# A change to a kernel

A Trainium2 kernel in Tile. Each change is traced through the code before it is run; then its result is given, and at the end why.

## The inputs

From the reference program:

~~~python
D_MODEL = 1024
BATCH = 1
SEQ = 1024
DEPTH = 1
GRID_W = 64
CTX_LEN = 256
MLSTM_HEADS = 4
MLSTM_DH = 128
MLSTM_W = MLSTM_HEADS * MLSTM_DH
MLSTM_CHUNK = 64
QK_CONV = 3
N_GATES = 4 * MLSTM_HEADS
ATTN_HEADS = 8
KV_HEADS = 2
ATTN_DH = 64
ATTN_W = ATTN_HEADS * ATTN_DH
KV_W = KV_HEADS * ATTN_DH
GQA_GROUP = ATTN_HEADS // KV_HEADS
WINDOW = 128
ATTN_BLOCK = 128
ROPE_BASE = 10000.0
ROPE_AXIS_PAIRS = ATTN_DH // 4
MIX_W = MLSTM_W + ATTN_W
IN_SPLITS = (2 * MLSTM_W, 3 * MLSTM_W, 4 * MLSTM_W, 4 * MLSTM_W + N_GATES,
             4 * MLSTM_W + N_GATES + ATTN_W, 4 * MLSTM_W + N_GATES + ATTN_W + KV_W)
IN_COLS = 4 * MLSTM_W + N_GATES + ATTN_W + 2 * KV_W
D_FF = 2816
FFN_CONV = 3
EPS = 1e-6
POOL_WINDOWS = (2, 4, 8, 16)
POOL_GROUP = D_MODEL // 8
POOL_WIDTH = len(POOL_WINDOWS) * POOL_GROUP
DIL_PAIRS = ((128, 1), (512, 4), (2048, 16))
DIL_HEADS_PER_GROUP = 4
DIL_HEADS = len(DIL_PAIRS) * DIL_HEADS_PER_GROUP
DIL_HEAD_DIM = 64
REL_BUCKETS = 32
def setup_inputs(seed=0):
    out = dict(first_inputs(seed))
    for name, value in second_inputs(seed + 1).items():
        if name != "x":
            out[name + "_2"] = value
    return out
def setup_inputs(seed=0):
    import zlib
    import numpy as np
    out = dict(_drawn_inputs(seed))
    spreads = {}
    factors = {'ctx': 2.746,
     'norm_mix': 8.0,
     'norm_ffn': 7.132,
     'qk_conv_b': 64.0,
     'mlstm_norm': 8.0,
     'attn_sink': 8.0,
     'ffn_conv_b': 8.0,
     'attn_norm_g_2': 4.157,
     'pool_scale_2': 6.547,
     's5_a_re_2': 64.0,
     's5_a_im_2': 28.352,
     's5_log_dt_2': 30.144,
     's5_b_re_2': 40.448,
     's5_b_im_2': 39.688,
     's5_c_re_2': 40.776,
     's5_c_im_2': 39.776,
     'ffn_norm_g_2': 13.094,
     'final_norm_g_2': 8.019,
     'rel_bias_2': 3.092}
    for name, (base, spread) in spreads.items():
        noise = np.random.default_rng([zlib.crc32(name.encode()), seed]).standard_normal(out[name].shape)
        drawn = base * np.exp(spread * noise) if base else spread * noise
        out[name] = jnp.asarray(drawn.astype(out[name].dtype))
    for name, factor in factors.items():
        out[name] = (out[name] * factor).astype(out[name].dtype)
    return out
~~~

## The kernel

This version passes the check below. Parts that the changes do not touch are left out, as marked.

~~~python
import math
from contextlib import ExitStack
import numpy as np
import concourse.bass as bass
import concourse.tile as tile
from concourse import mybir
F32 = mybir.dt.float32
F32R = mybir.dt.float32r
BF16 = mybir.dt.bfloat16
AF = mybir.ActivationFunctionType
ALU = mybir.AluOpType
AX = mybir.AxisListType
PSUM = bass.MemoryType.PSUM
DRAM = bass.MemoryType.DRAM
P = 128
D = 1024
T = 1024
KC = D // P
SLOT = 8 * 129
NCTX = 256
# ... lines 21 to 70 left out
    cos = np.zeros((P, T), np.float32)
    sin = np.zeros((P, T), np.float32)
    for p in range(P):
        d = p % 64
        ax, half, i = d // 32, (d % 32) // 16, d % 16
        ang = ((r if ax == 0 else c) * inv[i]).astype(np.float32)
        cos[p] = np.cos(ang)
        sin[p] = np.sin(ang) * (-1.0 if half == 0 else 1.0)
# ... lines 79 to 106 left out
def layout(i):
    A = {}
# ... lines 109 to 116 left out
    W = 512
    o = 0
    qm, km, vm, om = (w_in[:, j * W : (j + 1) * W] for j in range(4))
# ... lines 120 to 122 left out
    qa = w_in[:, o : o + 512]
    o += 512
    ka = w_in[:, o : o + 128]
    va = w_in[:, o + 128 : o + 256]
    A["w_tm"] = np.ascontiguousarray(np.concatenate([vm, va, gates], 1).reshape(KC, P, 656))
    perm = [h for j in range(4) for h in (j, j + 4)]
    qa = qa.reshape(D, 8, 64)[:, perm].reshape(D, 512)
    A["w_fm1"] = fm(np.concatenate([km, qm, om, qa, ka], 1))
    A["gate_b"] = np.ascontiguousarray(i["gate_b"].reshape(1, 16))
    cw = i["qk_conv_w"][0]
# ... lines 133 to 214 left out
class Kern:
    def __init__(self, ctx, tc, A, OUT, dbg):
        self.ctx, self.tc, self.nc, self.A, self.OUT, self.dbg = ctx, tc, tc.nc, A, OUT, dbg
        self.n = 0
# ... lines 219 to 225 stand in the diff
        self.dp = pool("dp", 1, space=DRAM)
    def nm(self, s):
        self.n += 1
        return f"{s}_{self.n}"
    def big(self, name="t", dt=F32):
        return self.slot(name, dt)[:, 0:T]
    def slot(self, name="t", dt=F32):
        return self.s4.tile([P, SLOT], dt, tag="s4", name=self.nm(name))
    def small(self, w, name="c", bufs=None):
        return self.sm.tile([P, w], F32, tag=f"sm{w}", name=self.nm(name), bufs=bufs or 4)
    def pmm(self):
        return self.mm.tile([P, T], F32, tag="mm", name=self.nm("mm"))
    def pax(self, w=512):
        return self.ax.tile([P, w], F32, tag="ax", name=self.nm("ax"))
    def c(self, name):
        o, w = CONST_W[name]
        return self.const[:, o : o + w]
    def smc(self, name, j):
        o, w = SM[name]
        return self.smalls[:, o + j : o + j + 1]
    def setup(self):
        nc, cp, A = self.nc, self.cp, self.A
# ... lines 248 to 254 left out
        self.identb = cp.tile([P, P], BF16, name="identb")
        nc.vector.tensor_copy(self.identb, self.c("ident"))
    def load_w(self, src, kw):
        nc = self.nc
        w = self.wp.tile([P, kw], F32, tag="w", name=self.nm("w"), bufs=3)
        nc.sync.dma_start(w, src)
        hi = self.wp.tile([P, kw], F32R, tag="wh", name=self.nm("wh"))
        lo = self.wp.tile([P, kw], F32R, tag="wl", name=self.nm("wl"))
        nc.scalar.activation(hi, w, AF.Copy)
        nc.vector.tensor_tensor(lo, w, hi.bitcast(F32), ALU.subtract)
        return hi, lo
    def gemm(self, hi, lo, targets, first=True, last=True, k0=0):
        nc = self.nc
        n = len(targets[0][1])
        for k in range(n):
            wh = hi[:, (k0 + k) * P : (k0 + k + 1) * P]
            wl = lo[:, (k0 + k) * P : (k0 + k + 1) * P]
            s = first and k == 0
            e = last and k == n - 1
            for ps, xh, xl in targets:
                nc.tensor.matmul(ps, lhsT=wh, rhs=xh[k], start=s, stop=False)
            for ps, xh, xl in targets:
                nc.tensor.matmul(ps, lhsT=wh, rhs=xl[k], start=False, stop=False)
            for ps, xh, xl in targets:
                nc.tensor.matmul(ps, lhsT=wl, rhs=xh[k], start=False, stop=e)
    def xtargets(self, ps, xh, xl):
        return [
            (ps[:, h * 512 : (h + 1) * 512], [t[:, h * 512 : (h + 1) * 512] for t in xh], [t[:, h * 512 : (h + 1) * 512] for t in xl])
            for h in range(2)
        ]
    def split(self, src, hi, lo, scale=None):
        nc = self.nc
        if scale is None:
            nc.scalar.activation(hi, src, AF.Copy)
            nc.vector.tensor_tensor(lo, src, hi.bitcast(F32), ALU.subtract)
        else:
            nc.scalar.activation(hi, src, AF.Copy, scale=scale)
            nc.vector.scalar_tensor_tensor(lo, src, scale, hi.bitcast(F32), ALU.mult, ALU.subtract)
# ... lines 293 to 301 left out
        for _ in range(3):
# ... lines 303 to 305 left out
    def sumsq(self, acc, x, first, g=None, w=T):
        nc = self.nc
        kw = {} if g is None else {"scale": g}
        if first:
            nc.scalar.activation(acc[:, :w], x, AF.Square, **kw)
        else:
            sq = self.big("sq")
            nc.scalar.activation(sq[:, :w], x, AF.Square, **kw)
            nc.vector.tensor_tensor(acc[:, :w], acc[:, :w], sq[:, :w], ALU.add)
# ... lines 315 to 317 left out
        ps = self.pax(2 * nb)
# ... lines 319 to 337 left out
    def rstd(self, acc, ntok):
        nc = self.nc
        nb = ntok // P
        v, y = self.small(nb, "v"), self.small(nb, "y")
        nc.vector.tensor_scalar(v, self.colsum(acc, ntok), 1.0 / D, EPS, ALU.mult, ALU.add)
        self.rsqrt(y, v, nb)
        return self.bcast(y, ntok)
# ... lines 345 to 356 left out
    def norm_split(self, x, r, g, s, hi, lo, w):
        nc = self.nc
        t = self.big("nt")
        nc.vector.tensor_tensor(t[:, :w], x, r, ALU.mult)
        h = self.big("nh")
        if s is None:
            nc.scalar.activation(h[:, :w], t[:, :w], AF.Copy, scale=g)
        else:
            nc.scalar.activation(h[:, :w], t[:, :w], AF.Identity, scale=g, bias=s)
        nc.scalar.activation(hi, h[:, :w], AF.Copy)
        nc.vector.tensor_tensor(lo, h[:, :w], hi.bitcast(F32), ALU.subtract)
# ... lines 368 to 380 stand in the diff
        nc.sync.dma_start(self.badaT, A["b_ada"])
        for a in (8, 32):
# ... lines 383 to 408 stand in the diff
            nc.sync.dma_start(
# ... lines 410 to 445 stand in the diff
        nc.vector.memset(G, 0.0)
        vx, va = [], []
        for b in range(5):
# ... lines 449 to 461 stand in the diff
            for b in range(10):
                ps = self.pax()
                pa = ps[:, :cw]
                for k in range(KC):
# ... lines 466 to 476 left out
                v = ep.tile([P, P], F32, tag="va", name=self.nm("va"), bufs=10)
# ... lines 478 to 480 left out
                for d, i in ((0, b), (1, ib)):
                    nc.vector.tensor_tensor(
                        G[:, :, d, i, :],
                        ps[:, 256 + 8 * d : 264 + 8 * d].rearrange("p (g h) -> p g h", g=2),
# ... lines 485 to 570 stand in the diff
            nc.sync.dma_start(t, A["xT"][m * P : (m + 1) * P, :])
            hi, lo = self.load_w(A["w_out"][m], D)
            ps = self.pmm()
            self.gemm(hi, lo, self.xtargets(ps, yh, yl))
            nc.vector.scalar_tensor_tensor(t, ps, self.adaT[:, 16 + m : 17 + m], t, ALU.mult, ALU.add)
            xs.append(t)
# ... lines 577 to 582 stand in the diff
        kx = [self.big("k0x"), self.big("k1x")]
        for v in range(2):
            nc.gpsimd.memset(kx[v], 0.0)
            nc.sync.dma_start(kx[v][64 * v : 64 * v + 64, :], kd[64 * v : 64 * v + 64, :])
        kc = (kc0, kc1)
        q = []
        for j in range(4):
# ... lines 590 to 599 stand in the diff
            W = nk * P
            tq = slice(n * P, (n + 1) * P)
            pv = self.pax()
            for v in range(2):
                mx, den = self.small(4, "mx"), self.small(4, "den")
                ss = []
                for j in range(4):
                    ps = self.pmm()
                    nc.tensor.matmul(ps[:, 0:256], lhsT=q[j][:, tq], rhs=kc[v], start=True, stop=True)
# ... lines 609 to 615 stand in the diff
                        mask = self.const[:, o : o + 768].rearrange("p (a c) -> p a c", a=2)[:, :, 0:256]
                        sw, pw = (t.rearrange("p (a c) -> p a c", a=2) for t in (sw, pw))
                    nc.vector.tensor_tensor_reduce(sw, pw, mask, 1.0, -3e38, ALU.add, ALU.max, mx[:, j : j + 1])
# ... lines 619 to 631 left out
                for k in range(nk):
# ... lines 633 to 635 left out
                    t = self.sm.tile([P, 512], F32, tag="it", name=self.nm("pt"), bufs=2)
                    if k % 2:
                        nc.vector.tensor_copy(t, pt)
                    else:
                        nc.scalar.activation(t, pt, AF.Copy)
# ... lines 641 to 649 stand in the diff
        nc.vector.scalar_tensor_tensor(y[:, 1:w], ps[:, 0 : w - 1], self.smc(wn + "0", j), y[:, 1:w], ALU.mult, ALU.add)
        nc.vector.scalar_tensor_tensor(y[:, 0 : w - 1], ps[:, 1:w], self.smc(wn + "2", j), y[:, 0 : w - 1], ALU.mult, ALU.add)
    def mlstm(self, ep, km, kc, qm, vx, so, G):
        nc = self.nc
        ID, ones = self.c("ident"), self.ones
        t128 = lambda n: ep.tile([P, P], F32, tag="t_" + n, name=self.nm(n))
# ... lines 656 to 658 left out
        e, lf = t128("br"), t128("lf")
# ... lines 660 to 666 left out
        b, cums = t128("b"), t128("cums")
# ... lines 668 to 688 left out
        pm = self.pax(64)
# ... lines 690 to 693 left out
        M = t128("M")
        nc.vector.tensor_tensor_scan(M, br, self.c("wmask")[:, 0:P], m0c, ALU.max, ALU.add)
        Mn = t128("Mn")
# ... lines 697 to 702 left out
        emt, wst, ast, m0b = t128("emt"), t128("wst"), t128("ast"), t128("m0b")
        nc.vector.tensor_tensor(emt, cums, q[:, 0:128], ALU.add)
        nc.scalar.activation(emt, emt, AF.Exp, scale=-1.0)
        nc.vector.tensor_copy(m0b, q[:, 128:256])
        nc.vector.tensor_tensor(wst, b, q[:, 256:384], ALU.subtract)
        nc.scalar.activation(wst, wst, AF.Exp)
# ... lines 709 to 727 stand in the diff
                nc.tensor.transpose(kT[n // 4][:, (n % 4) * P : (n % 4 + 1) * P], src, ID)
            kw = []
            for d in range(2):
                t = self.big("kw").rearrange("p (n e) -> p n e", n=8)
                tc_ = ep.tile([P, 2, P], F32, tag="kwc", name=self.nm("kwc"), bufs=2)
# ... lines 733 to 748 left out
            for d in range(2):
                S = self.slot("st").rearrange("p (n e) -> p n e", n=8)
                prev = None
                for i0 in range(0, 9, 3):
                    pp = self.pax()
# ... lines 754 to 757 left out
                    for i in range(i0, i0 + 3):
                        o = (i - i0) * 129
                        c = col(d, i, h)
                        if i == 0:
                            dst = ep.tile([P, 129], F32, tag="st0", name=self.nm("st0"), bufs=2)
                            nc.vector.tensor_copy(dst, pp[:, o : o + 129])
                        else:
                            dst = S[:, i - 1, :]
# ... lines 766 to 772 left out
            for half in range(2):
# ... lines 774 to 777 left out
                for d in range(2):
                    pd = self.pax()
                    for j in range(4):
                        c = col(d, blk(d, half * 4 + j + 2), h)
                        nc.tensor.matmul(
# ... lines 783 to 787 left out
                            skip_group_check=True,
                        )
                    it = self.sm.tile([P, 512], F32, tag="it", name=self.nm("it"), bufs=2)
                    dt = self.sm.tile([P, 512], F32, tag="dt", name=self.nm("dt"), bufs=2)
# ... lines 792 to 798 stand in the diff
                    sl = slice(half * 512, half * 512 + 512)
                    nc.vector.scalar_tensor_tensor(PT[d][:, sl], ps, sc, dt, ALU.mult, ALU.mult)
                    nc.vector.tensor_tensor(QI[d][:, sl], qm[h][:, sl], it, ALU.mult)
# ... lines 802 to 827 left out
                            nc.vector.scalar_tensor_tensor(t, o, r, t, ALU.mult, ALU.add)
# ... lines 829 to 835 stand in the diff
            nc.vector.tensor_reduce(out=v, in_=sq.rearrange("p (n e) -> p n e", n=8), op=ALU.add, axis=AX.X)
            nc.vector.tensor_scalar(v, v, 1.0 / 128, EPS, ALU.mult, ALU.add)
            y = self.small(8, "hy")
# ... lines 839 to 842 left out
            for half in range(2):
                pt = self.pax()
                for j in range(4):
                    n = half * 4 + j
# ... lines 847 to 857 stand in the diff
            for k in range(KC):
                self.sumsq(acc, xs[k], k == 0)
            r = self.rstd(acc, T)
            hh, hl = [], []
            for k in range(KC):
# ... lines 863 to 866 left out
            j0 = 0
            for pn in PIECES1:
                gh, gl = [], []
                for j in range(j0, j0 + pn):
# ... lines 871 to 874 left out
                    pv = self.pmm()
                    self.gemm(hi, lo, self.xtargets(pv, hh, hl))
                    y = tmp("y")
                    c = lambda i: cw[:, i * 22 + j : i * 22 + j + 1]
                    nc.scalar.activation(y, pa, AF.Identity, scale=c(1), bias=c(3))
                    nc.vector.scalar_tensor_tensor(y[:, 1:T], pa[:, 0 : T - 1], c(0), y[:, 1:T], ALU.mult, ALU.add)
# ... lines 881 to 887 stand in the diff
                for m in range(KC):
                    hi, lo = self.load_w(A["w_down"][m, :, j0 * P : (j0 + pn) * P], pn * P)
                    ps = self.pmm()
                    self.gemm(hi, lo, self.xtargets(ps, gh, gl))
                    nc.vector.scalar_tensor_tensor(xs[m], ps, self.adaT[:, 40 + m : 41 + m], xs[m], ALU.mult, ALU.add)
# ... lines 893 to 896 left out
    def block2_norm(self, xs):
        nc, A = self.nc, self.A
        acc, accg = self.big("acc"), self.big("accg")
# ... lines 900 to 905 left out
        self.xh, self.xl, self.xd = [], [], []
# ... lines 907 to 919 left out
    def tm_weights(self, src, cw):
        nc = self.nc
        wh, wl = [], []
        per = T // cw
# ... lines 924 to 938 left out
    def spill(self, name, t):
        d = self.dp.tile([P, T], F32, name=self.nm(name), tag=self.nm(name))
        self.nc.sync.dma_start(d, t)
        return d
    def stick(self):
        nc, tc, A = self.nc, self.tc, self.A
        out = []
        with tc.tile_pool(name="sb", bufs=1) as fp:
# ... lines 947 to 980 left out
            for h in range(4):
                q, k = qk[h]
                o = self.big("osb")
                for Q in range(2):
                    po = self.pax()
                    S = half("S")
# ... lines 987 to 1018 left out
    def dilated(self):
        nc, tc, A = self.nc, self.tc, self.A
        ID = self.c("ident")
        out = []
        with tc.tile_pool(name="dl", bufs=1) as fp:
# ... lines 1024 to 1031 left out
            for g, dil in enumerate((1, 4, 8)):
# ... lines 1033 to 1067 left out
                for m in range(4):
# ... lines 1069 to 1071 left out
                    pv = ps.rearrange("p (l s) -> p l s", s=dil)
# ... lines 1073 to 1088 left out
                nt = [self.big("num") for _ in range(2)]
                for n in range(8):
                    prev = n > 0 if g == 0 else (n % 2 == 1 if g == 1 else False)
# ... lines 1092 to 1098 stand in the diff
                        ps = self.pax()
                        for r in range(2):
# ... lines 1101 to 1111 left out
                    for c in range(c0, 256, P):
                        pp = self.pax()
# ... lines 1114 to 1121 left out
                    pv = self.pax(256)
# ... lines 1123 to 1188 left out
    def s5(self):
        nc, tc, A = self.nc, self.tc, self.A
        ID = self.c("ident")
        V, G = nc.vector, nc.gpsimd
        out = []
        with tc.tile_pool(name="s5", bufs=1) as fp:
# ... lines 1195 to 1313 left out
            for tau in range(8):
                ps = self.pax()
                self.tm_gemm(ps, lambda x: x[:, tau:T:8], wh, wl)
                for q in range(4):
                    nc.scalar.activation(X[q][:, :, tau, :], ps[:, q * P : (q + 1) * P].rearrange("p (g c) -> p g c", g=8), AF.Copy)
            db = self.big("db")[:, 0:512]
            nc.sync.dma_start(db, A["s5_d"][0].partition_broadcast(P))
            KD = self.dp.tile([32, 16, 240], F32, name=self.nm("KD"), tag="KD")
            zz = self.big("zz")
# ... lines 1323 to 1329 stand in the diff
                CL = fp.tile([P, 8, 9, 16], F32, tag="CL", name=self.nm("CL"))
                CT = fp.tile([P, 8, 9, 16], F32, tag="CT", name=self.nm("CT"))
                b4 = lambda x: x.unsqueeze(2).to_broadcast([P, 8, 9, 16])
                l4 = lambda x: x[:, gs, :].unsqueeze(3).to_broadcast([P, 8, 9, 16])
# ... lines 1334 to 1367 left out
                pc, pss, t8 = (fp.tile([P, 8, 1], F32, tag="ph" + n, name=self.nm("ph")) for n in "cst")
# ... lines 1369 to 1404 left out
                S = v8(self.big("S"))
# ... lines 1406 to 1428 left out
                Yg = self.big("Yg").rearrange("p (k f) -> p k f", k=8)
                nc.scalar.activation(Yg.rearrange("p k (g c) -> p g k c", g=8), Y, AF.Gelu_apprx_tanh)
# ... lines 1431 to 1441 stand in the diff
                ps = []
                for j in (m, 4 + m):
                    hi, lo = self.load_w(A["w_glu"][j], 512)
                    p = self.pmm()
# ... lines 1446 to 1454 left out
    def pool(self):
        nc, tc, A = self.nc, self.tc, self.A
        out = []
        with tc.tile_pool(name="po", bufs=1) as fp:
            rec = fp.tile([P, 16], F32, name="rec")
            nc.sync.dma_start(rec, A["pool_rec"])
            wp = fp.tile([P, 4, P], F32, name="pw")
            nc.sync.dma_start(wp, A["pool_w"].rearrange("g c d -> c g d"))
            for g in range(4):
                hi, lo = self.load_w(A["w_pool"][g], D)
                ps = self.pmm()
                self.gemm(hi, lo, self.xtargets(ps, self.xh, self.xl))
                u = self.big("u")
                nc.scalar.activation(u, ps, AF.Copy)
                s = u
                for e in range(g + 1):
                    k = 1 << e
                    n = self.big("ws")
                    nc.vector.tensor_tensor(n[:, k:T], s[:, k:T], s[:, 0 : T - k], ALU.add)
                    nc.vector.tensor_copy(n[:, 0:k], s[:, 0:k])
                    s = n
                w = 2 << g
                p = self.big("p")
                nc.vector.tensor_tensor(p[:, 0:w], s[:, 0:w], rec[:, 0:w], ALU.mult)
                nc.vector.tensor_tensor(p[:, 0:w], p[:, 0:w], u[:, 0:w], ALU.subtract)
                nc.vector.scalar_tensor_tensor(p[:, w:T], s[:, w:T], 1.0 / w, u[:, w:T], ALU.mult, ALU.subtract)
                py = self.pmm()
                for c in range(2):
                    nc.tensor.matmul(py[:, c * 512 : (c + 1) * 512], lhsT=wp[:, g, :], rhs=p[:, c * 512 : (c + 1) * 512], start=True, stop=True)
                y = self.big("yp")
                nc.scalar.activation(y, py, AF.Copy, scale=self.smc("pool_scale", g))
# ... lines 1486 to 1493 stand in the diff
            for d in ys[b]:
# ... lines 1495 to 1497 left out
                self.split(t, hi, lo, scale=0.5 if b == 3 else None)
# ... lines 1499 to 1515 stand in the diff
                    nc.vector.scalar_tensor_tensor(g, g, 1.0, pb, ALU.add, ALU.mult)
                    nc.gpsimd.tensor_tensor(mg[m], mg[m], g, ALU.add)
        mh, ml = [], []
        for m in range(KC):
            self.dump(f"mg{m}", mg[m])
            hi, lo = self.big("mh", F32R), self.big("ml", F32R)
# ... lines 1522 to 1527 stand in the diff
            nc.sync.dma_start(t, self.xd[m])
            hi, lo = self.load_w(A["w_out2"][m], D)
            ps = self.pmm()
            self.gemm(hi, lo, self.xtargets(ps, mh, ml))
# ... lines 1532 to 1535 left out
    def block2_ffn(self, xs):
        nc, tc, A = self.nc, self.tc, self.A
        acc = self.big("acc")
# ... lines 1539 to 1541 left out
        hh, hl = [], []
# ... lines 1543 to 1547 left out
        with tc.tile_pool(name="f2", bufs=1) as fp:
            j0 = 0
            for pn in PIECES1:
                gh, gl = [], []
                for j in range(j0, j0 + pn):
                    hi, lo = self.load_w(A["w_up2"][j], D)
                    pa = self.pmm()
                    self.gemm(hi, lo, self.xtargets(pa, hh, hl))
# ... lines 1556 to 1565 stand in the diff
                for m in range(KC):
                    hi, lo = self.load_w(A["w_down2"][m, :, j0 * P : (j0 + pn) * P], pn * P)
                    ps = self.pmm()
                    self.gemm(hi, lo, self.xtargets(ps, gh, gl))
                    nc.vector.tensor_tensor(xs[m], ps, xs[m], ALU.add)
                j0 += pn
        acc = self.big("acc")
# ... lines 1573 to 1578 left out
def build(nc, tc, A, OUT, dbg=None):
    with ExitStack() as ctx:
        K = Kern(ctx, tc, A, OUT, dbg)
        K.setup()
        xs = K.block1_mix()
        K.block1_ffn(xs)
        K.block2_norm(xs)
        ys = {}
        ys[2] = K.stick()
# ... lines 1588 to 1594 stand in the diff
    from concourse.bass_utils import run_bass_kernel_spmd
    arrays = layout({n: np.asarray(v) for n, v in inputs.items()})
    nc = bacc.Bacc("TRN2", target_bir_lowering=False, num_devices=1)
    A, maps = {}, {}
    for n, a in arrays.items():
        maps[f"in_{n}_dram"] = a
        A[n] = nc.dram_tensor(f"in_{n}_dram", a.shape, mybir.dt.from_np(a.dtype), kind="ExternalInput").ap()
# ... lines 1602 to 1606 left out
~~~

## The check

Each version is built for the chip and then run in the instruction-level simulator with its race detector on. The run must end, and the outputs must be finite and agree with the reference within bounds. A version can fail by a data race, a semaphore race, a deadlock, NaN or inf, wrong values, a read of memory that it has not written, or a refusal by the build. The simulator fills memory that was never written with NaN and refuses most reads of bytes that still belong to an earlier tile. Tile gives a tile its slot at its first write; tiles of one tag take their slots in the order in which the code first writes them, while other ready work may be reordered; a deadlock over slots is found when the kernel is built.

## Change 1, to the kernel above

~~~diff
--- before.py
+++ after.py
@@ -219,7 +219,7 @@
         pool = lambda name, bufs, **k: ctx.enter_context(tc.tile_pool(name=name, bufs=bufs, **k))
         self.cp = pool("cp", 1)
         self.wp = pool("wp", 2)
-        self.s4 = pool("s4", 34)
+        self.s4 = pool("s4", 31)
         self.sm = pool("sm", 3)
         self.mm = pool("mm", 2, space=PSUM)
         self.ax = pool("ax", 4, space=PSUM)
@@ -368,13 +368,13 @@
     def dump(self, name, ap):
         if self.dbg and name in self.dbg:
             self.nc.sync.dma_start(self.dbg[name], ap)
-    def ada_setup(self):
+    def ada_setup(self, pp):
         nc, A = self.nc, self.A
         self.csil = []
         for n in ("c", "c_ctx"):
             t = self.big(n)
             nc.sync.dma_start(t, A[n].partition_broadcast(P) if A[n].ndim == 1 else A[n][0].partition_broadcast(P))
-            s = self.big(n + "s")
+            s = pp.tile([P, D], F32, name="csil") if n == "c" else self.big(n + "s")
             nc.scalar.activation(s, t, AF.Silu)
             self.csil.append(s)
         self.badaT = self.cp.tile([P, 48], F32, name="badaT")
@@ -383,26 +383,75 @@
             nc.vector.tensor_scalar(self.badaT[:, a : a + 8], self.badaT[:, a : a + 8], 1.0, None, ALU.add)
         self.adaT = self.cp.tile([P, 48], F32, name="adaT")
         self.adaC = self.cp.tile([P, 16], F32, name="adaC")
-    def ada_cols(self, mt, which):
+    def ada_cols(self, mt, ctx=False):
         nc = self.nc
         w = self.wp.tile([P, D], F32, tag="w", name=self.nm("wa"), bufs=3)
         nc.sync.dma_start(w, self.A["w_ada"][mt])
-        for i in which:
-            dst = (self.adaT, self.adaC)[i]
-            junk = self.sm.tile([P, D], BF16, tag="junk", name=self.nm("junk"), bufs=1)
-            nc.vector.tensor_tensor_reduce(
-                junk, w, self.csil[i], 1.0, self.badaT[:, mt : mt + 1], ALU.mult, ALU.add, dst[:, mt : mt + 1]
-            )
+        junk = self.sm.tile([P, D], BF16, tag="junk", name=self.nm("junk"), bufs=1)
+        nc.vector.tensor_tensor_reduce(
+            junk, w, self.csil[0], 1.0, self.badaT[:, mt : mt + 1], ALU.mult, ALU.add, self.adaT[:, mt : mt + 1]
+        )
+        if ctx:
+            t = self.big("wac")
+            nc.gpsimd.tensor_tensor(t, w, self.csil[1], ALU.mult)
+            s = self.small(1, "ac")
+            nc.scalar.activation(t, t, AF.Copy, accum_out=s)
+            nc.vector.tensor_tensor(self.adaC[:, mt : mt + 1], s, self.badaT[:, mt : mt + 1], ALU.add)
     def block1_mix(self):
         nc, tc, A = self.nc, self.tc, self.A
         ex = ExitStack()
         ep = ex.enter_context(tc.tile_pool(name="b1", bufs=1))
-        self.ada_setup()
+        ex2 = ExitStack()
+        pp = ex2.enter_context(tc.tile_pool(name="b1p", bufs=1))
         xs = []
         for k in range(KC):
             t = self.big("x")
             nc.sync.dma_start(t, A["xT"][k * P : (k + 1) * P, :])
             xs.append(t)
+        self.ada_setup(pp)
+        acc = self.big("acc")
+        for k in range(KC):
+            self.sumsq(acc, xs[k], k == 0)
+        rx = self.rstd(acc, T)
+        gmix = lambda t, k: nc.vector.tensor_tensor(t[:, 8 + k : 9 + k], t[:, 8 + k : 9 + k], self.smc("norm_mix", k), ALU.mult)
+        hh, hl = [], []
+        for k in range(KC):
+            self.ada_cols(k, True)
+            self.ada_cols(8 + k, True)
+            gmix(self.adaT, k)
+            hi, lo = self.big("hh", F32R), self.big("hl", F32R)
+            self.norm_split(xs[k], rx, self.adaT[:, 8 + k : 9 + k], self.adaT[:, k : k + 1], hi, lo, T)
+            hh.append(hi)
+            hl.append(lo)
+        spill = {}
+        cos, sin = self.big("cos"), self.big("sin")
+        def project(m, ch=None, cl=None):
+            hi, lo = self.load_w(A["w_fm1"][m], D)
+            ps = self.pmm()
+            tg = self.xtargets(ps, hh, hl)
+            pc = None
+            if ch:
+                pc = self.pax()[:, :NCTX]
+                tg.append((pc, ch, cl))
+            self.gemm(hi, lo, tg)
+            return ps, pc
+        def rope(ps):
+            s, r = self.big("ro"), self.big("rot")
+            nc.vector.stream_shuffle(r, ps, mask=[(j + 16) % 32 for j in range(32)])
+            nc.vector.tensor_tensor(s, ps, cos, ALU.mult)
+            nc.vector.tensor_tensor(r, r, sin, ALU.mult)
+            nc.vector.tensor_tensor(s, s, r, ALU.add)
+            return s
+        def silu_conv(y, ps, w, j):
+            self.conv3(y, ps, w, "cw", "cb", j)
+            nc.scalar.activation(y, y, AF.Silu)
+        for m in (8, 9, 10, 11):
+            ps, _ = project(m)
+            s = self.big("so")
+            nc.scalar.activation(s, ps, AF.Sigmoid)
+            spill[m] = self.spill("so", s)
+        nc.sync.dma_start(cos, A["rcos"])
+        nc.sync.dma_start(sin, A["rsin"])
         cx = []
         for j in range(2):
             t = self.big("cx")
@@ -410,36 +459,31 @@
                 t.rearrange("p (k t) -> p k t", k=4), A["ctxT"][j * 512 : (j + 1) * 512, :].rearrange("(k p) t -> p k t", p=P)
             )
             cx += [t[:, k * NCTX : (k + 1) * NCTX] for k in range(4)]
-        ax_, ac_ = self.big("ax"), self.big("ac")
+        ac = self.big("ac")
         for k in range(KC):
-            self.sumsq(ax_, xs[k], k == 0)
-        rx = self.rstd(ax_, T)
-        for k in range(KC):
-            self.sumsq(ac_, cx[k], k == 0, w=NCTX)
-        rc = self.rstd(ac_, NCTX)
-        for k in range(KC):
-            self.ada_cols(k, (0, 1))
-            self.ada_cols(8 + k, (0, 1))
-            for t in (self.adaT, self.adaC):
-                nc.vector.tensor_tensor(t[:, 8 + k : 9 + k], t[:, 8 + k : 9 + k], self.smc("norm_mix", k), ALU.mult)
-        self.dump("ada", self.adaT[:, 0:16])
-        hh, hl, ch, cl = [], [], [], []
+            self.sumsq(ac, cx[k], k == 0, w=NCTX)
+        rc = self.rstd(ac, NCTX)
+        ch, cl = [], []
         cht = [self.big("ch", F32R) for _ in range(2)]
         clt = [self.big("cl", F32R) for _ in range(2)]
         for k in range(KC):
-            hi, lo = self.big("hh", F32R), self.big("hl", F32R)
-            self.norm_split(xs[k], rx, self.adaT[:, 8 + k : 9 + k], self.adaT[:, k : k + 1], hi, lo, T)
-            hh.append(hi)
-            hl.append(lo)
+            gmix(self.adaC, k)
             sl = slice((k % 4) * NCTX, (k % 4 + 1) * NCTX)
             hi, lo = cht[k // 4][:, sl], clt[k // 4][:, sl]
             self.norm_split(cx[k], rc, self.adaC[:, 8 + k : 9 + k], self.adaC[:, k : k + 1], hi, lo, NCTX)
             ch.append(hi)
             cl.append(lo)
-        if self.dbg and "hx" in self.dbg:
-            for k in range(KC):
-                nc.sync.dma_start(self.dbg["hx"][k * P : (k + 1) * P], hh[k].bitcast(F32))
-                nc.sync.dma_start(self.dbg["hxl"][k * P : (k + 1) * P], hl[k].bitcast(F32))
+        for m in (12, 13, 14, 15):
+            ps, _ = project(m)
+            spill[m] = self.spill("qa", rope(ps))
+        kc0 = ep.tile([P, NCTX], F32, name="kc0")
+        kc1 = ep.tile([P, NCTX], F32, name="kc1")
+        nc.gpsimd.memset(kc0, 0.0)
+        nc.gpsimd.memset(kc1, 0.0)
+        ps, pc = project(16, ch, cl)
+        nc.scalar.activation(kc0[0:64, :], pc[0:64, :], AF.Copy)
+        nc.scalar.activation(kc1[64:128, :], pc[64:128, :], AF.Copy)
+        spill[16] = self.spill("ka", rope(ps))
         gb = ep.tile([P, 16], F32, name="gb")
         nc.sync.dma_start(gb, A["gate_b"][0].partition_broadcast(P))
         G = ep.tile([P, 2, 2, 16, 4], F32, name="G")
@@ -449,13 +493,13 @@
             t = self.slot("vx").rearrange("p (b h e) -> p b h e", b=2, h=4)
             nc.vector.memset(t[:, :, :, 128:129], 1.0)
             vx += [t[:, 0], t[:, 1]]
-        for c0, cw, per in ((0, 384, 2), (384, 272, 3)):
+        for c0, cw, per in ((384, 272, 3), (0, 384, 2)):
             wth, wtl = [], []
             for k0 in range(0, KC, per):
                 nk = min(per, KC - k0)
                 w = self.wp.tile([P, nk * cw], F32, tag="w", name=self.nm("wt"), bufs=3)
                 nc.sync.dma_start(w.rearrange("p (k c) -> p k c", k=nk), A["w_tm"][k0 : k0 + nk, :, c0 : c0 + cw].rearrange("k p c -> p k c"))
-                hi, lo = self.slot("wth", F32R)[:, : nk * cw], self.slot("wtl", F32R)[:, : nk * cw]
+                hi, lo = self.slot("wth", F32R)[:, : nk * cw], pp.tile([P, T], F32R, tag="wtl", name=self.nm("wtl"), bufs=4)[:, : nk * cw]
                 self.split(w, hi, lo)
                 wth += [hi[:, j * cw : (j + 1) * cw] for j in range(nk)]
                 wtl += [lo[:, j * cw : (j + 1) * cw] for j in range(nk)]
@@ -485,86 +529,33 @@
                         gb[:, 8 * d : 8 * d + 8].rearrange("p (g h) -> p g h", g=2),
                         ALU.add,
                     )
-        so, qd = [], []
-        cos, sin = self.big("cos"), self.big("sin")
-        nc.sync.dma_start(cos, A["rcos"])
-        nc.sync.dma_start(sin, A["rsin"])
-        kc0 = ep.tile([P, NCTX], F32, name="kc0")
-        kc1 = ep.tile([P, NCTX], F32, name="kc1")
-        nc.gpsimd.memset(kc0, 0.0)
-        nc.gpsimd.memset(kc1, 0.0)
-        for m in (16, 12, 13, 14, 15, 8, 9, 10, 11):
-            hi, lo = self.load_w(A["w_fm1"][m], D)
-            ps = self.pmm()
-            tg = self.xtargets(ps, hh, hl)
-            if m == 16:
-                pc = self.pax()
-                tg.append((pc[:, :NCTX], ch, cl))
-            self.gemm(hi, lo, tg)
-            s = self.big("so")
-            if m < 12:
-                nc.scalar.activation(s, ps, AF.Sigmoid)
-            else:
-                r = self.big("rot")
-                nc.vector.stream_shuffle(r, ps, mask=[(j + 16) % 32 for j in range(32)])
-                nc.vector.tensor_tensor(s, ps, cos, ALU.mult)
-                nc.vector.tensor_tensor(r, r, sin, ALU.mult)
-                nc.vector.tensor_tensor(s, s, r, ALU.add)
-            sd = self.dp.tile([P, T], F32, name=self.nm("sod"), tag=f"sod{m}")
-            nc.sync.dma_start(sd, s)
-            if m < 12:
-                so.append(sd)
-            elif m < 16:
-                qd.append(sd)
-            else:
-                kd = sd
-                nc.scalar.activation(kc0[0:64, :], pc[0:64, :NCTX], AF.Copy)
-                nc.scalar.activation(kc1[64:128, :], pc[64:128, :NCTX], AF.Copy)
-        for k in range(KC):
-            self.ada_cols(16 + k, (0,))
-            self.ada_cols(24 + k, (0,))
-            self.ada_cols(32 + k, (0,))
-            nc.vector.tensor_tensor(self.adaT[:, 32 + k : 33 + k], self.adaT[:, 32 + k : 33 + k], self.smc("norm_ffn", k), ALU.mult)
-            self.ada_cols(40 + k, (0,))
-        km, kc, qm = [], [], []
-        for m in range(8):
-            hi, lo = self.load_w(A["w_fm1"][m], D)
-            ps = self.pmm()
-            tg = self.xtargets(ps, hh, hl)
-            if m < 4:
-                pc = self.pax()
-                tg.append((pc[:, :NCTX], ch, cl))
-            self.gemm(hi, lo, tg)
-            j = m - 4 if m >= 4 else m + 4
-            y = self.big("qk")
-            self.conv3(y, ps, T, "cw", "cb", j)
-            nc.scalar.activation(y, y, AF.Silu)
-            if m < 4:
-                km.append(y)
-                y = ep.tile([P, NCTX], F32, tag="kc", name=self.nm("kc"), bufs=4)
-                self.conv3(y, pc, NCTX, "cw", "cb", j)
-                nc.scalar.activation(y, y, AF.Silu)
-                kc.append(y)
-            else:
-                qm.append(y)
+        later = list(range(16, 48))
+        km, qm, kc = [], [], []
         for h in range(4):
-            self.dump(f"km{h}", km[h])
-            self.dump(f"qm{h}", qm[h])
-        ym = self.mlstm(ep, km, kc, qm, vx, so, G)
-        for h in range(4):
-            if ym:
-                self.dump(f"ym{h}", ym[h])
+            for m in (h, 4 + h):
+                ps, pc = project(m, *((ch, cl) if m < 4 else ()))
+                y = self.big("qk")
+                j = m - 4 if m >= 4 else m + 4
+                silu_conv(y, ps, T, j)
+                (km if m < 4 else qm).append(self.spill("qk", y))
+                if m < 4:
+                    y = ep.tile([P, NCTX], F32, tag="kc", name=self.nm("kc"), bufs=4)
+                    silu_conv(y, pc, NCTX, j)
+                    kc.append(y)
+                for _ in range(4):
+                    c = later.pop(0)
+                    self.ada_cols(c)
+                    if 32 <= c < 40:
+                        nc.vector.tensor_tensor(self.adaT[:, c : c + 1], self.adaT[:, c : c + 1], self.smc("norm_ffn", c - 32), ALU.mult)
+        ex2.close()
+        mp = ex.enter_context(tc.tile_pool(name="b1m", bufs=1))
+        ym = self.mixers(mp, km, kc, qm, vx, [spill[m] for m in range(8, 12)], G, [spill[m] for m in range(12, 16)], spill[16], kc0, kc1, va)
         yh, yl = [], []
-        for h in range(4):
+        for t in ym:
             hi, lo = self.big("yh", F32R), self.big("yl", F32R)
-            self.split(ym[h], hi, lo)
+            self.split(t, hi, lo)
             yh.append(hi)
             yl.append(lo)
-        ah, al = self.window(ep, qd, kd, kc0, kc1, va)
-        for j in range(4):
-            self.dump(f"ya{j}", ah[j].bitcast(F32))
-        yh += ah
-        yl += al
         xs = []
         for m in range(KC):
             t = self.big("x")
@@ -577,6 +568,21 @@
             self.dump(f"x1{m}", t)
         ex.close()
         return xs
+    def mixers(self, ep, km, kc, qm, vx, so, G, qd, kd, kc0, kc1, va):
+        lstm = self.mlstm(ep, km, kc, qm, vx, so, G)
+        win = self.window(ep, qd, kd, kc0, kc1, va)
+        next(lstm)
+        next(win)
+        ym = []
+        for h in range(4):
+            ym.append(next(lstm))
+            self.dump(f"ym{h}", ym[h])
+            next(win)
+            next(win)
+        ya = next(win)
+        for j in range(4):
+            self.dump(f"ya{j}", ya[j])
+        return ym + ya
     def window(self, ep, qd, kd, kc0, kc1, va):
         nc, A = self.nc, self.A
         ID = self.c("ident")
@@ -590,10 +596,9 @@
             t = self.big("qa")
             nc.sync.dma_start(t, qd[j])
             q.append(t)
-        ah = [self.big("ah", F32R) for _ in range(4)]
-        al = [self.big("al", F32R) for _ in range(4)]
         sink = ep.tile([P, 8], F32, name="sink")
         nc.sync.dma_start(sink, A["sink"][0].partition_broadcast(P))
+        yield
         for n in range(8):
             lo_, hi_ = max(0, n - 1), min(8, n + 2)
             nk = 2 + hi_ - lo_
@@ -609,7 +614,7 @@
                     nc.tensor.matmul(ps[:, 256:512], lhsT=q[j][:, tq], rhs=kx[v][:, lo_ * P : (lo_ + 2) * P], start=True, stop=True)
                     if nk == 5:
                         nc.tensor.matmul(ps[:, 512:640], lhsT=q[j][:, tq], rhs=kx[v][:, (lo_ + 2) * P : hi_ * P], start=True, stop=True)
-                    s = self.slot("ws")[:, 0:640]
+                    s = ep.tile([P, 640], F32, tag="ws", name=self.nm("ws"), bufs=4)
                     sw, pw, mask = s[:, :W], ps[:, :W], self.c("wmask")[:, :W]
                     if n == 0:
                         o = CONST_W["wmask"][0]
@@ -641,9 +646,13 @@
                     vb = va[k] if k < 2 else va[2 + lo_ + k - 2]
                     nc.tensor.matmul(pv[64 * v : 64 * v + 64, :], lhsT=vb[:, 64 * v : 64 * v + 64], rhs=t, start=k == 0, stop=k == nk - 1)
             for j in range(4):
-                nc.scalar.activation(ah[j][:, tq], pv[:, j * P : (j + 1) * P], AF.Copy)
-                nc.vector.tensor_tensor(al[j][:, tq], pv[:, j * P : (j + 1) * P], ah[j][:, tq].bitcast(F32), ALU.subtract)
-        return ah, al
+                nc.scalar.activation(q[j][:, tq], pv[:, j * P : (j + 1) * P], AF.Copy)
+            yield
+        yield q
+    def gtile(self, fp, j):
+        if j < 3:
+            return fp.tile([P, T], F32R, tag="g", name=self.nm("g"), bufs=6)
+        return self.big("g", F32R)
     def conv3(self, y, ps, w, wn, bn, j):
         nc = self.nc
         nc.scalar.activation(y[:, :w], ps[:, :w], AF.Identity, scale=self.smc(wn + "1", j), bias=self.smc(bn, j))
@@ -709,19 +718,21 @@
         nc.vector.tensor_scalar(wst, wst, sc, None, ALU.mult)
         nc.vector.tensor_tensor(ast, m0b, q[:, 256:384], ALU.subtract)
         nc.scalar.activation(ast, ast, AF.Exp)
-        ym = []
         masks = []
         for n in ("mfwd", "mbwd"):
-            mk = ep.tile([P, 512], BF16, tag=n, name=self.nm(n))
-            nc.vector.tensor_copy(mk.rearrange("p (j t) -> p j t", j=4), self.c(n).unsqueeze(1).to_broadcast([P, 4, P]))
+            mk = ep.tile([P, P], BF16, tag=n, name=self.nm(n))
+            nc.vector.tensor_copy(mk, self.c(n))
             masks.append(mk)
-        for n_, t_ in (("b", b), ("lf", lf), ("cums", cums), ("M", M), ("Mn", Mn), ("wst", wst), ("ast", ast), ("m0b", m0b), ("emt", emt)):
-            self.dump("m_" + n_, t_)
-        if self.dbg and "m_stop" in self.dbg:
-            return []
+        yield
         blk = lambda d, i: (i if i < 2 else i) if d == 0 else (1 - i if i < 2 else 11 - i)
         col = lambda d, i, h: d * 64 + i * 4 + h
+        kmd, qmd = km, qm
+        km, qm = [], []
         for h in range(4):
+            for l, d in ((km, kmd), (qm, qmd)):
+                t = self.big("kq")
+                nc.sync.dma_start(t, d[h])
+                l.append(t)
             kT = [self.pax() for _ in range(3)]
             for n in range(10):
                 src = kc[h][:, n * P : (n + 1) * P] if n < 2 else km[h][:, (n - 2) * P : (n - 1) * P]
@@ -792,7 +803,7 @@
                     for j in range(4):
                         c = col(d, blk(d, half * 4 + j + 2), h)
                         nc.scalar.activation(it[:, j * P : (j + 1) * P], pd[:, j * P : (j + 1) * P], AF.Exp, bias=m0b[:, c : c + 1])
-                    nc.tensor.matmul(pd, lhsT=self.identb, rhs=masks[d], start=False, stop=True, skip_group_check=True)
+                    nc.tensor.matmul(pd, lhsT=self.identb, rhs=masks[d].unsqueeze(1).to_broadcast([P, 4, P]), start=False, stop=True, skip_group_check=True)
                     for j in range(4):
                         c = col(d, blk(d, half * 4 + j + 2), h)
                         nc.scalar.activation(dt[:, j * P : (j + 1) * P], pd[:, j * P : (j + 1) * P], AF.Exp, bias=b[:, c : c + 1])
@@ -829,7 +840,6 @@
             self.dump(f"hid{h}", hid)
             sg = self.big("sg")
             nc.sync.dma_start(sg, so[h])
-            ym.append(sg)
             sq = self.big("hsq")
             nc.scalar.activation(sq, hid, AF.Square)
             v = self.small(8, "hv")
@@ -847,11 +857,11 @@
                     nc.tensor.transpose(pt[:, j * P : (j + 1) * P], hid[:, n * P : (n + 1) * P], ID)
                 sl = slice(half * 512, half * 512 + 512)
                 nc.vector.scalar_tensor_tensor(sg[:, sl], pt, self.smc("mlstm_norm", h), sg[:, sl], ALU.mult, ALU.mult)
-        return ym
+            yield sg
     def block1_ffn(self, xs):
         nc, tc, A = self.nc, self.tc, self.A
         with tc.tile_pool(name="f1", bufs=1) as fp:
-            tmp = lambda n: fp.tile([P, T], F32, tag="tmp", name=self.nm(n), bufs=4)
+            tmp = lambda n: fp.tile([P, T], F32, tag="tmp", name=self.nm(n), bufs=2)
             cw = fp.tile([P, 4 * 22], F32, name="fcw")
             nc.sync.dma_start(cw, A["ffn_conv"])
             acc = self.big("acc")
@@ -881,7 +891,7 @@
                     nc.vector.scalar_tensor_tensor(y[:, 0 : T - 1], pa[:, 1:T], c(2), y[:, 0 : T - 1], ALU.mult, ALU.add)
                     nc.scalar.activation(y, y, AF.Gelu_apprx_tanh)
                     nc.vector.tensor_tensor(y, y, pv, ALU.mult)
-                    hi, lo = self.big("gh", F32R), self.big("gl", F32R)
+                    hi, lo = self.gtile(fp, j - j0), self.gtile(fp, j - j0)
                     self.split(y, hi, lo)
                     gh.append(hi)
                     gl.append(lo)
@@ -1092,7 +1102,7 @@
                     k0, c0 = ((n - 1) * P, 0) if prev else (n * P, P)
                     W = 256 - c0
                     sl = slice(n * P, (n + 1) * P)
-                    s4 = self.big("ds").rearrange("p (h c) -> p h c", h=4)
+                    s4 = fp.tile([P, 4, 256], F32, tag="ds", name=self.nm("ds"), bufs=2)
                     m4, d4 = mst[:, g, 0, :, n], mst[:, g, 1, :, n]
                     nm = self.small(4, "nm")
                     for j in range(2):
@@ -1323,7 +1333,7 @@
             G.memset(zz, 0.0)
             for j in range(4):
                 nc.sync.dma_start(KD.rearrange("g c k -> (g c) k")[j * 128 : (j + 1) * 128, 0:112], zz[:, 0:112])
-            yh, yl = [], []
+            yh, yl, y5d = [], [], []
             for q in range(4):
                 gs = slice(8 * q, 8 * q + 8)
                 v8 = lambda x: x.rearrange("p (g c) -> p g c", g=8)
@@ -1431,11 +1441,13 @@
                 pm = self.pmm()
                 for tau in range(8):
                     nc.tensor.transpose(pm[:, tau * P : (tau + 1) * P], Yg[:, tau, :], ID)
-                hi, lo = self.big("y5h", F32R), self.big("y5l", F32R)
-                nv = lambda x: x.rearrange("p (c k) -> p k c", k=8)
-                pv = pm.rearrange("p (k c) -> p k c", k=8)
-                nc.scalar.activation(nv(hi), pv, AF.Copy)
-                V.tensor_tensor(nv(lo), pv, nv(hi).bitcast(F32), ALU.subtract)
+                y5 = self.big("y5")
+                nc.scalar.activation(y5.rearrange("p (c k) -> p k c", k=8), pm.rearrange("p (k c) -> p k c", k=8), AF.Copy)
+                y5d.append(self.spill("y5", y5))
+            for d in y5d:
+                t, hi, lo = self.big("y5"), self.big("y5h", F32R), self.big("y5l", F32R)
+                nc.sync.dma_start(t, d)
+                self.split(t, hi, lo)
                 yh.append(hi)
                 yl.append(lo)
             for m in range(4):
@@ -1486,8 +1498,17 @@
                 self.dump(f"ypool{g}", y)
                 out.append(self.spill("yp", y))
         return out
-    def merge(self, ys):
+    def gate(self, b, m):
+        hi, lo = self.load_w(self.A["w_gate"][b, m], D)
+        pg = self.pmm()
+        self.gemm(hi, lo, self.xtargets(pg, self.xh, self.xl))
+        g = self.big("g")
+        self.nc.scalar.activation(g, pg, AF.Tanh, scale=0.5)
+        return g
+    def merge(self, ys, gd):
         nc, tc, A = self.nc, self.tc, self.A
+        ex = ExitStack()
+        fp = ex.enter_context(tc.tile_pool(name="mg", bufs=8))
         mg = []
         for b in range(4):
             yh, yl = [], []
@@ -1499,17 +1520,17 @@
                 yh.append(hi)
                 yl.append(lo)
             for m in range(KC):
-                hi, lo = self.load_w(A["w_gate"][b, m], D)
-                pg = self.pmm()
-                self.gemm(hi, lo, self.xtargets(pg, self.xh, self.xl))
-                g = self.big("g")
-                nc.scalar.activation(g, pg, AF.Tanh, scale=0.5)
+                if (b, m) in gd:
+                    g = self.big("g")
+                    nc.sync.dma_start(g, gd[b, m])
+                else:
+                    g = self.gate(b, m)
                 kw = len(yh) * P
                 hi, lo = self.load_w(A[f"w_br{b}"][m], kw)
                 pb = self.pmm()
                 self.gemm(hi, lo, self.xtargets(pb, yh, yl))
                 if b == 0:
-                    t = self.big("mg")
+                    t = fp.tile([P, T], F32, tag="mg", name=self.nm("mg"))
                     nc.vector.scalar_tensor_tensor(t, g, 1.0, pb, ALU.add, ALU.mult)
                     mg.append(t)
                 else:
@@ -1522,6 +1543,7 @@
             self.split(mg[m], hi, lo, scale=0.5)
             mh.append(hi)
             ml.append(lo)
+        ex.close()
         xs = []
         for m in range(KC):
             t = self.big("x")
@@ -1556,10 +1578,10 @@
                     hi, lo = self.load_w(A["w_up2"][22 + j], D)
                     pv = self.pmm()
                     self.gemm(hi, lo, self.xtargets(pv, hh, hl))
-                    y = fp.tile([P, T], F32, tag="tmp", name=self.nm("y"), bufs=4)
+                    y = fp.tile([P, T], F32, tag="tmp", name=self.nm("y"), bufs=2)
                     nc.scalar.activation(y, pa, AF.Silu)
                     nc.vector.tensor_tensor(y, y, pv, ALU.mult)
-                    hi, lo = self.big("gh", F32R), self.big("gl", F32R)
+                    hi, lo = self.gtile(fp, j - j0), self.gtile(fp, j - j0)
                     self.split(y, hi, lo)
                     gh.append(hi)
                     gl.append(lo)
@@ -1588,7 +1610,8 @@
         ys[1] = K.dilated()
         ys[3] = K.s5()
         ys[0] = K.pool()
-        xs = K.merge(ys)
+        gd = {(b, m): K.spill("gd", K.gate(b, m)) for b in (1, 2, 3) for m in range(KC)}
+        xs = K.merge(ys, gd)
         K.block2_ffn(xs)
 def kernel(**inputs):
     import concourse.bacc as bacc
~~~

### Trace

1. Hunks in order:
   - `s4` goes from 34 to 31 slots.
   - `ada_setup(pp)` puts the silu of `c` in pool `b1p`.
   - `ada_cols` keeps the Vector reduce for `adaT`. The `adaC` column now comes from a GpSimd product, a ScalarE `accum_out` and an add.
   - `block1_mix` is reordered: x norm, projections 8-11, context norm, 12-15, 16, the token-major pass, then q/k, with results spilled to DRAM.
   - `wtl` moves to `b1p` (4 slots) and the two column passes swap.
   - `mixers` drives `mlstm` and `window` as generators.
   - `window` writes its output into `q`, and `ws` becomes a 4-slot pool tag.
   - `gtile` adds tag `g` (6 slots), and `tmp` drops to 2.
   - The masks shrink to 128 columns with a broadcast.
   - `mlstm` reloads `kq`.
   - `ds` gets 2 pool slots, and `y5` is spilled then split later.
   - `gate` is factored out, with 24 gates precomputed and spilled.
   - `mg` goes to a pool of 8.
   - `block2_ffn` also takes `tmp` 2 and `gtile`.

2. Slots of `s4` in the x norm. `xs` takes 8, then the `c` tiles, the `c_ctx` silu, `acc` and `sq`. In the k loop the live set is 8-k inputs, 2(k+1) of `hh`/`hl`, the context silu, perhaps `rx`, and `wac`, `nt`, `nh`. At k=7 this is 1+16+1+1+3 = 22. This fits in 31.

3. Context part. `cos` and `sin` get slots at their DMAs, after projections 8-11. Live: 16 `hh`/`hl`, 2 tables, 2 `cx`, `ac` or `rc` (at most 2), 4 `ch`/`cl`, `nt`, `nh` = 28. The context silu was last read at `ada_cols(15, True)`. Does `rope` run before the tables are loaded? Its first call is in the m=12 loop, after both DMAs in code order, so Tile records the read after the write.

4. Token-major part. After m=16 the tables are free. Live: 16+4, plus 5 `vx`, plus `wth`. Pass (384, 272, 3) makes 3 groups of 816, 816 and 544 columns. Pass (0, 384, 2) makes 4 groups of 768. Widths fit 1032 in `wth` and 1024 in `wtl`. The peak is 25+4 = 29. `wtl` is requested 3+4 times over 4 slots. The fifth request waits for the first pass's matmuls, which wait on nothing later. The branch choosing vx, va or gates is left out; the gate read at `ps[:, 256 + 8 * d ...]` needs 272 columns and so belongs to the 384 pass, whichever pass comes first.

5. `ada_cols`. Is `adaC` the same value? The old reduce started from `badaT`. The new one sums the product into `s` and adds `badaT`, which gives the same sum. The GpSimd product reads `w`, `csil[1]` and writes `t`, all SBUF, so no PSUM access arises. The accumulator adds fp32 results along the free dim. `later` has 32 entries and pops 4 per m over 8 m values, 16 to 47, all before `ex2.close()`. `csil[0]` therefore lives long enough. Columns 32-39 receive `norm_ffn` with index c-32. `gmix` touches column 8+k of `adaT` and `adaC` once each, before the norm reading it.

6. q/k projections. `project(m, *((ch, cl) if m < 4 else ()))` gives the context target to m 0-3. The order 0,4,1,5,... appends `km`, `qm`, `kc` in head order. j = m-4 or m+4 as before. Slots: 16+4+5 plus `qk` stays below 31.

7. Pool nesting. `b1` opens, `b1p` opens and closes, `b1m` opens, and `ex.close()` ends `b1m` then `b1`. That is stack order. `kc`, `va`, `G`, `kc0` and `kc1` are in `b1` and survive the close. `vx` is in `s4`.

8. Generators. `window` yields once after setup, once per n for 8 blocks, then `q`. The driver calls 1 + 8 + 1. `mlstm` yields once, then 4 times `sg`; the driver calls 1 + 4. The counts agree. Is a PSUM tile held across a yield? In `window`, `pv` is last read by the four activations before the yield. In `mlstm`, `sg` is produced after the last `pt` read. The 4 `ax` and 2 `mm` slots are not held crosswise.

9. Overwriting `q`. Block n+1 reads other columns. Tile orders the write after those matmuls. Rows 64v and column block j match the old `ah` layout, and `ym + ya` keeps the order of weights in `w_out`.

10. Slots in the mixers: vx 5, kx 2, q 4, finished `sg` 3, `kq` 2, kw 2, S 2, PT 2, QI 2, hid, sg, hsq = 27 at head 3, even with nothing released. The final split holds at most 1+16 = 17. `ws`: each v needs 4 tiles of 640, W is at most 640, and the next v waits on this v's transposes, which come earlier in code.

11. Mask matmul. `masks[d].unsqueeze(1).to_broadcast([P, 4, P])` is a moving operand of 4x128 = 512 elements, step 0 in one later dim, into the 512 columns of `pd`. Partitions come from dim 0, and 512 columns is one bank. Values equal the old four copies. Whether the builder wants equal ranks is not visible; element counts match.

12. FFN. `xs` 8 and `hh`/`hl` 16 are 24. The old version kept 2·pn more under 34, so pn is at most 5. The new one keeps 2(pn-3), at most 4, so 28. `g` takes 6 for j-j0 of 0-2, exactly 6 slots. The printed `tmp` use is one `y` per j, so 2 suffice; lines 863-866 are left out. During the norm: 8+16+`nt`, `nh`, r = 27.

13. Block 2. `s5` used to hold up to 6 split tiles by q=3 and now holds none in the loop, which outweighs the 3 lost slots there. The reload holds 16+8+1 = 25. `merge` loses 8 `mg` tiles from `s4`, and after b=0 the `xh`/`xl` tiles have no reader, since `gd` holds b 1-3. `ds` leaves `s4` for 2 pool slots used within one n. The live sets of `stick`, of `dilated` before its n loop and of `s5` before its q loop lie in left-out lines, so their fit in 31 cannot be counted.

14. Space per partition. `s4` gives back 3·4128 = 12384 B. The old `b1` had at least va 5120, kc 4096, kc0/kc1 2048, gb 64, G 1024, masks 2048, kwc 2048, st0 about 1088, sink 32 and ten t128 tags 5120, i.e. 22688 B.
    - New `b1`+`b1p`: 12352+20480-12384 = 20448.
    - `b1`+`b1m`: 22688-1536+10240-12384 = 19008, hidden tags equal on both sides.
    - `f1`: 8192+24576+352-12384 = 20736.
    - `mg`: 32768-12384 = 20384.
    - The `dl` pool grows 8192, less than the saving.

    Every printed sum stays under what the passing version already placed. The new tag `sm1` costs at most about 128 B.

15. Weighing. No printed line gives a wrong value, an unwritten read or an illegal operand. The riskiest new access is the write into `q[j][:, tq]`, closed by its place after both v loops with no later read of those columns as queries. What remains is a slot deadlock in unprinted parts of block 2 with 31 slots, and the rank of the broadcast mask. The expectation is a pass.

Verdict before the run: it passes the check (chance of passing: 80 in 100).

### Result

The version passed the check.

## Why change 1 passed

A near version deadlocked:

~~~text
DeadlockException: Deadlock detected!
Tile mg_2679_16505 (needed by I-16506, InstTensorScalarPtr from kernel.py::1525) is waiting for a slot of tag 's4' of pool 's4' (bufs=31); all of that tag's slots are held by bh_2599_15855, bh_2602_15861, bh_2605_15867, bh_2608_15873, bl_2600_15856, bl_2603_15862, bl_2606_15868, bl_2609_15874, g_2674_16472, mg_2619_15965, mg_2629_16055, mg_2639_16145, mg_2649_16235, mg_2659_16325, mg_2669_16415, xh_1582_9798, xh_1586_9806, xh_1590_9814, xh_1594_9822, xh_1598_9830, xh_1602_9838, xh_1606_9846, xh_1610_9854, xl_1583_9799, xl_1587_9807, xl_1591_9815, xl_1595_9823, xl_1599_9831, xl_1603_9839, xl_16 [cut]
[cut]
~~~

From that version to this one:

~~~diff
--- before.py
+++ after.py
@@ -1499,6 +1499,15 @@
                 out.append(self.spill("yp", y))
         return out
-    def merge(self, ys):
+    def gate(self, b, m):
+        hi, lo = self.load_w(self.A["w_gate"][b, m], D)
+        pg = self.pmm()
+        self.gemm(hi, lo, self.xtargets(pg, self.xh, self.xl))
+        g = self.big("g")
+        self.nc.scalar.activation(g, pg, AF.Tanh, scale=0.5)
+        return g
+    def merge(self, ys, gd):
         nc, tc, A = self.nc, self.tc, self.A
+        ex = ExitStack()
+        fp = ex.enter_context(tc.tile_pool(name="mg", bufs=8))
         mg = []
         for b in range(4):
@@ -1512,9 +1521,9 @@
                 yl.append(lo)
             for m in range(KC):
-                hi, lo = self.load_w(A["w_gate"][b, m], D)
-                pg = self.pmm()
-                self.gemm(hi, lo, self.xtargets(pg, self.xh, self.xl))
-                g = self.big("g")
-                nc.scalar.activation(g, pg, AF.Tanh, scale=0.5)
+                if (b, m) in gd:
+                    g = self.big("g")
+                    nc.sync.dma_start(g, gd[b, m])
+                else:
+                    g = self.gate(b, m)
                 kw = len(yh) * P
                 hi, lo = self.load_w(A[f"w_br{b}"][m], kw)
@@ -1522,5 +1531,5 @@
                 self.gemm(hi, lo, self.xtargets(pb, yh, yl))
                 if b == 0:
-                    t = self.big("mg")
+                    t = fp.tile([P, T], F32, tag="mg", name=self.nm("mg"))
                     nc.vector.scalar_tensor_tensor(t, g, 1.0, pb, ALU.add, ALU.mult)
                     mg.append(t)
@@ -1535,4 +1544,5 @@
             mh.append(hi)
             ml.append(lo)
+        ex.close()
         xs = []
         for m in range(KC):
@@ -1601,5 +1611,6 @@
         ys[3] = K.s5()
         ys[0] = K.pool()
-        xs = K.merge(ys)
+        gd = {(b, m): K.spill("gd", K.gate(b, m)) for b in (1, 2, 3) for m in range(KC)}
+        xs = K.merge(ys, gd)
         K.block2_ffn(xs)
 def kernel(**inputs):
~~~

A place where 31 slots would not suffice without this change is `merge` at b=0. Held in `s4` are 16 `xh`/`xl` tiles, 8 split tiles of the branch and one `g`: 25. Eight accumulators would make 33, above 31 but within the old 34.

The near version shows it. Its message has a seventh `mg` waiting (`mg_2679_16505`) while the slots are held by 4 `bh`, 4 `bl`, `g_2674_16472`, 6 `mg` and the `xh`/`xl` tiles (list cut). With 16 of the last, 4+4+1+6+16 = 31. `g` cannot be freed, because the waiting instruction is the one that reads it. `xh`/`xl` still had gate products to feed.

A line that keeps this version right is `t = fp.tile([P, T], F32, tag="mg", name=self.nm("mg"))`, in a pool with `bufs=8`. The peak at b=0 falls to about 25. Spilling the gates of b 1 to 3 through `gd` also leaves `xh`/`xl` without readers after b=0. By the count, the pool alone removes this wait; that variant was not run.

The rule comes from the message: a first write waits while every slot of its tag is held. `ex.close()` comes after the splits that read `mg`.

On a chip. No chip run of this version is shown, and a pass in the simulator leaves that open.

The trace in hindsight. The forecast was right. Step 13 decided it, with "`merge` loses 8 `mg` tiles from `s4`" and the readerless `xh`/`xl`, but it never formed the sum: 16+8+1 = 25 now, 33 with `mg` in `s4`.

The recounts in steps 2, 3, 4, 10, 12 and 14 hold (22, 28, 29, 27, 28, and 20448, 19008, 20736, 20384 B).

Steps 4, 12 and 13 leaned on left-out lines. Step 15 named the write into `q` as riskiest, while the near run failed over slots in `merge`. The pass settles the open doubts: the unprinted live sets of block 2 fit in 31 slots, and the builder takes the broadcast mask.

To carry over. When a shared tag loses slots, add up for each phase the tiles that still have a reader, including accumulators built one per trip beside the operands of every trip. Compare the last trip's sum with the new slot count.
